# A change to a kernel

A Trainium2 kernel in Tile. Each change is traced through the code before it is run; then its result is given, and at the end why.

## The inputs

From the reference program:

~~~python
D_MODEL = 2048
BATCH = 1
SEQ = 512
DEPTH = 1
N_META = 16
EPS = 1e-6
D_MIX = D_MODEL
GLA_WIDTH = D_MIX // 4
GLA_HEADS = 4
GLA_DV = GLA_WIDTH // GLA_HEADS
GLA_DK = GLA_DV // 2
GLA_RANK = 16
GLA_TAU = 16.0
GLA_CHUNK = 64
DIFF_WIDTH = D_MIX // 4
DIFF_HEADS = 4
DIFF_DV = DIFF_WIDTH // DIFF_HEADS
DIFF_DQK = DIFF_DV // 2
Q_BLOCK = 128
N_BUCKETS = 32
MAX_DISTANCE = 128
SSD_WIDTH = D_MIX // 2
SSD_HEADDIM = 64
SSD_HEADS = SSD_WIDTH // SSD_HEADDIM
SSD_GROUPS = 2
SSD_STATE = 128
SSD_CONV = 5
SSD_CHUNK = 128
SSD_CONV_DIM = SSD_WIDTH + 2 * SSD_GROUPS * SSD_STATE
IN_SIZES = (
    GLA_HEADS * GLA_DK, GLA_HEADS * GLA_DK, GLA_WIDTH, GLA_WIDTH, 2 * GLA_RANK,
    2 * DIFF_HEADS * DIFF_DQK, 2 * DIFF_HEADS * DIFF_DQK, DIFF_WIDTH, DIFF_WIDTH,
    SSD_WIDTH, SSD_CONV_DIM, 2 * SSD_HEADS,
)
IN_TOTAL = sum(IN_SIZES)
kernel_name = 'hybrid_gla_diffattn_ssd_encoder'
_first_inputs = setup_inputs
_narrow_inputs = setup_inputs
~~~

The reference program's inputs, by name, type and shape:

~~~text
x: float32 [1, 512, 2048]
meta_tokens: float32 [16, 2048]
rel_bias: float32 [32, 4]
final_norm_w: float32 [2048]
norm_w: float32 [1, 2048]
w_in: float32 [1, 2048, 6208]
w_out: float32 [1, 2048, 2048]
gla_wa2: float32 [1, 2, 16, 256]
gla_ba: float32 [1, 2, 256]
gla_norm_w: float32 [1, 128]
diff_lambda: float32 [1, 4, 64]
diff_norm_w: float32 [1, 128]
conv_w: float32 [1, 5, 1536]
conv_b: float32 [1, 1536]
ssd_A_log: float32 [1, 2, 16]
ssd_dt_bias: float32 [1, 2, 16]
ssd_D: float32 [1, 16]
ssd_norm_w: float32 [1, 1024]
~~~

## The kernel

This version passes the check below. Parts that the changes do not touch are left out, as marked.

~~~python
from contextlib import ExitStack
import math
import concourse.bass as bass
import concourse.tile as tile
from concourse import mybir
from concourse._compat import with_exitstack
F32 = mybir.dt.float32
F32R = mybir.dt.float32r
U32 = mybir.dt.uint32
AF = mybir.ActivationFunctionType
ALU = mybir.AluOpType
AX = mybir.AxisListType
PSUM = bass.MemoryType.PSUM
DRAM = bass.MemoryType.DRAM
P = 128
NM = 16
S = 512
L = NM + S
HA = NM + 2 * P
HB = L - HA
HL = L // 2
D = 2048
KT = D // P
EPS = 1e-6
NC = 4
C_GQ, C_GK, C_GV, C_GG, C_CODE = 0, 256, 512, 1024, 1536
C_DQ, C_DK, C_DV, C_DG = 1568, 2080, 2592, 3104
C_Z, C_X, C_B, C_C, C_DT = 3616, 4640, 5664, 5920, 6176
NTAB = 1040
LAMBDA_INIT = 0.8 - 0.6 * math.exp(-0.3 * 0)
M_ID, M_LE, M_GE, M_ONE, M_DU, M_GT, M_LT, M_LEC, M_GEC = range(9)
def mm(nc, out, lhsT, rhs, start=True, stop=True):
    nc.tensor.matmul(out, lhsT=lhsT, rhs=rhs, start=start, stop=stop)
@with_exitstack
def encoder_kernel(ctx, tc, x, meta, rel_bias, final_norm_w, norm_w, w_in, w_out, gla_wa2, gla_ba,
                   gla_norm_w, diff_lambda, diff_norm_w, conv_w, conv_b, A_log, dt_bias, ssd_D,
                   ssd_norm_w, masks, umask, onehot, pick, out):
    nc = tc.nc
    ctx.enter_context(nc.allow_low_precision(reason="operands split exactly into two float32r parts"))
    ctx.enter_context(nc.allow_non_contiguous_dma(reason="small parameter rows"))
    const = ctx.enter_context(tc.tile_pool(name="const", bufs=1))
    upool = ctx.enter_context(tc.tile_pool(name="upool", bufs=1))
    wpool = ctx.enter_context(tc.tile_pool(name="wpool", bufs=2))
    wk = ctx.enter_context(tc.tile_pool(name="wk", bufs=1))
    small = ctx.enter_context(tc.tile_pool(name="small", bufs=4))
    dram = ctx.enter_context(tc.tile_pool(name="dram", bufs=1, space=DRAM))
    ps_m = ctx.enter_context(tc.tile_pool(name="ps_m", bufs=4, space=PSUM))
    ps_b = ctx.enter_context(tc.tile_pool(name="ps_b", bufs=4, space=PSUM))
    def pm():
        return ps_m.tile([P, 512], F32, name="pm", tag="pm")
    def pb():
        return ps_b.tile([P, 512], F32, name="pb", tag="pb")
    BUFS = {"ya": 12, "o": 8, "st": 12, "ev": 4, "w": 8}
    def slot(tag, shape=None, dt=F32, name=None):
        return wk.tile(shape or [P, 532], dt, name=name or tag, tag=tag, bufs=BUFS[tag])
    def cpy(out, in_, **kw):
        nc.scalar.activation(out, in_, AF.Copy, **kw)
    tt = nc.vector.tensor_tensor
    ts_ = nc.vector.tensor_scalar
    stt = nc.vector.scalar_tensor_tensor
    gtt = nc.gpsimd.tensor_tensor
    xv = x.rearrange("b (t p) d -> (b t) p d", p=P)
    xt = {}
    def load_x(t):
        for j in range(4):
            xt[t, j] = slot("ya" if t < 2 else "o", [P, 512], name="xt")
            nc.sync.dma_start(xt[t, j], xv[t][:, j * 512:(j + 1) * 512])
    warm = const.tile([P, 1], F32, name="warm")
    nc.vector.memset(warm, 0.0)
    nc.scalar.activation(warm, warm, AF.Exp)
    zp = const.tile([P, 15, 64], F32, name="zp")
    nc.vector.memset(zp, 0.0)
    vz = [zp[:, 2 * i:2 * i + 2].rearrange("p a b -> p (a b)") for i in range(4)]
    wz = [zp[:, 8 + 2 * i:10 + 2 * i].rearrange("p a b -> p (a b)") for i in range(2)]
    kz = [zp[:, 12 + i] for i in range(2)]
    ez = [zp[:, 14, NM * i:NM * i + NM] for i in range(4)]
    XE = const.tile([96, 512], F32R, name="XE")
    BE = const.tile([96, P], F32R, name="BE")
    RB = const.tile([96, 4], F32R, name="RB")
    cpy(XE, zp[0:96, 0:8].rearrange("p a b -> p (a b)"))
    cpy(BE, vz[0][0:96])
    cpy(RB, vz[0][0:96, 0:4])
    for i in range(2):
        mt = wpool.tile([P, 1024], F32, name="mt", tag="whi" if i else "wlo")
        nc.gpsimd.memset(mt, 0.0)
        nc.sync.dma_start(mt[0:NM], meta[:, i * 1024:(i + 1) * 1024])
        for j in range(2):
            xt[4, 2 * i + j] = mt[:, j * 512:(j + 1) * 512]
    load_x(0)
    mtile = const.tile([P, 5, P], F32, name="masks")
    nc.sync.dma_start(mtile[:, M_ID], masks[M_ID])
    ident = mtile[:, M_ID, :]
    load_x(1)
    vecs = slot("st", [92, P], name="vecs")
    nc.sync.dma_start(vecs[0:16], norm_w.rearrange("o (k p) -> (o k) p", p=P))
    nc.sync.dma_start(vecs[16:76], conv_w.rearrange("o k (j p) -> (o k j) p", p=P))
    nc.sync.dma_start(vecs[76:88], conv_b.rearrange("o (j p) -> (o j) p", p=P))
    nc.sync.dma_start(vecs[88:92].rearrange("h (z k) -> h z k", z=2),
                        gla_ba.rearrange("o z (h k) -> (o h) z k", h=4))
    mhalf = const.tile([P, 8], F32, name="mhalf")
    nc.gpsimd.memset(mhalf, -0.5)
    def rstd(ss, n, cols, rows=P):
        v = small.tile([P, 8], F32, name="rs_v", tag="rs_v")
        r = small.tile([P, 8], F32, name="rs_r", tag="rs_r")
        ts_(v[0:rows, 0:cols], ss, 1.0 / n, EPS, ALU.mult, ALU.add)
        gtt(r[0:rows, 0:cols], v[0:rows, 0:cols], mhalf[0:rows, 0:cols], ALU.pow)
        return r
    def wtile(shape, dt, name, tag):
        if tag is None:
            return wpool.tile(shape, dt, name=name, tag=name)
        return slot(tag, shape, dt, name=name)
    def wsplit(parts, shape, raw_tag=None, tag=None):
        raw = wtile(shape, F32, "wraw", raw_tag)
        for dst, src in parts(raw):
            nc.sync.dma_start(dst, src)
        hi = wtile(shape, F32R, "whi", tag)
        lo = wtile(shape, F32R, "wlo", tag)
        with tc.high_priority():
            cpy(hi, raw)
            tt(lo, raw, hi.bitcast(F32), ALU.subtract)
        return hi, lo
    win = w_in.rearrange("o (k p) c -> p (o k) c", p=P)
    wout = w_out.rearrange("o (k p) c -> p (o k) c", p=P)
    def t1_weights(c0, nk, tag):
        out_ = []
        for k0 in range(0, KT, 8):
            raw = wpool.tile([P, 8, P], F32, name="wraw")
            nc.sync.dma_start(raw, win[:, k0:k0 + 8, c0:c0 + P])
            for i in range(0, 8, nk):
                hi = slot(tag, [P, nk, P], F32R, name="whi")
                lo = slot(tag, [P, nk, P], F32R, name="wlo")
                cpy(hi, raw[:, i:i + nk])
                tt(lo, raw[:, i:i + nk], hi.bitcast(F32), ALU.subtract)
                out_.append((hi, lo))
        return out_
    def t1_half(acc, ws, hf):
        nk = KT // len(ws)
        o, us = (acc[0][:, 0:HA], slice(0, HA)) if hf == 0 else (acc[1][:, 0:HB], slice(HA, L))
        for k in range(KT):
            hi, lo = ws[k // nk]
            for n, (wt, ur) in enumerate(((hi, uh[k]), (hi, ul[k]), (lo, uh[k]))):
                mm(nc, o, wt[:, k % nk, :], ur[:, us], k == 0 and n == 0, k == KT - 1 and n == 2)
    def t1(cols, tokens=True):
        acc = (pm(), pm()) if tokens else (pm(),)
        for kc in range(2):
            ks = slice(kc * 8, kc * 8 + 8)
            c0 = cols[0][0]
            hi, lo = wsplit(lambda raw: [(raw, win[:, ks, c0:c0 + P])], [P, 8, P])
            for kk in range(8):
                k = kc * 8 + kk
                for n, (wt, ur) in enumerate(((hi, uh[k]), (hi, ul[k]), (lo, uh[k]))):
                    first = k == 0 and n == 0
                    last = k == KT - 1 and n == 2
                    if tokens:
                        mm(nc, acc[0][:, 0:HA], wt[:, kk, :], ur[:, 0:HA], first, last)
                        mm(nc, acc[1][:, 0:HB], wt[:, kk, :], ur[:, HA:L], first, last)
                    else:
                        mm(nc, acc[0], wt[:, kk, :], ur[:, NM:L], first, last)
        return acc if tokens else acc[0]
    def take(dst, acc, rows=slice(0, P), **kw):
        cpy(dst[rows, 0:HA], acc[0][rows, 0:HA], **kw)
        cpy(dst[rows, HA:L], acc[1][rows, 0:HB], **kw)
    def t2(src, c0, ah, al, off, order=tuple(range(KT)), nk=2):
        acc = [pm() for _ in range(NC)]
        for n in range(0, KT, nk):
            k0 = order[n]
            hi, lo = wsplit(lambda raw: [(raw, src[:, k0:k0 + nk, c0:c0 + 512])], [P, nk, 512])
            for t in range(NC):
                ts = slice(off + t * P, off + (t + 1) * P)
                for kk in range(nk):
                    k = k0 + kk
                    first = n == 0 and kk == 0
                    last = n == KT - nk and kk == nk - 1
                    mm(nc, acc[t], ah[k][:, ts], hi[:, kk, :], first, False)
                    mm(nc, acc[t], ah[k][:, ts], lo[:, kk, :], False, False)
                    mm(nc, acc[t], al[k][:, ts], hi[:, kk, :], False, last)
        return acc
    def v4(ap):
        return ap.rearrange("p (a b) -> p a b", a=4)
    uh = [upool.tile([P, L], F32R, name=f"uh{k}", tag=f"uh{k}") for k in range(KT)]
    ul = [upool.tile([P, L], F32R, name=f"ul{k}", tag=f"ul{k}") for k in range(KT)]
    b_w = t1_weights(C_B, 4, "st")
    comb_w = []
    for k0 in (0, 8):
        raw = slot("ev", [P, 8, 64], name="wraw")
        for i, c0 in enumerate((C_CODE, C_DT)):
            nc.sync.dma_start(raw[:, :, 32 * i:32 * i + 32], win[:, k0:k0 + 8, c0:c0 + 32])
        w_ = wpool.tile([P, 8, P], F32R, name="whi")
        cpy(w_[:, :, 0:64], raw)
        tt(w_[:, :, 64:P], raw, w_[:, :, 0:64].bitcast(F32), ALU.subtract)
        comb_w.append(w_)
    load_x(2)
    load_x(3)
    def comb_half(acc, hf):
        o, us = (acc[0][:, 0:HA], slice(0, HA)) if hf == 0 else (acc[1][:, 0:HB], slice(HA, L))
        for k in range(KT):
            for n, ur in enumerate((uh[k], ul[k])):
                mm(nc, o, comb_w[k // 8][:, k % 8, :], ur[:, us], k == 0 and n == 0, k == KT - 1 and n == 1)
    vt = const.tile([P, 92], F32, name="vt")
    pv = pb()
    nc.tensor.transpose(pv[:, 0:92], vecs, ident[0:92, 0:92])
    nc.vector.tensor_copy(vt, pv[:, 0:92])
    nw = vt[:, 0:16]
    gba = vt[:, 88:92]
    def normalize(t):
        rows = NM if t == 4 else P
        ss = small.tile([P, 1], F32, name="ss")
        ssq = small.tile([P, 5], F32, name="ssq", bufs=5)
        nc.gpsimd.memset(ssq[:, 4:5], EPS)
        for j in range(4):
            scr = slot("w")
            if j < (2 if t < 2 else 3):
                nc.scalar.activation(scr[0:rows, 0:512], xt[t, j][0:rows], AF.Square, scale=D ** -0.5,
                                     accum_out=ssq[0:rows, j:j + 1])
            else:
                nc.vector.tensor_tensor_reduce(scr[0:rows, 0:512], xt[t, j][0:rows], xt[t, j][0:rows], 1.0 / D, 0.0,
                                               ALU.mult, ALU.add, ssq[0:rows, j:j + 1])
        nc.vector.tensor_reduce(ss[0:rows], ssq[0:rows], AX.X, ALU.add)
        r = small.tile([P, 1], F32, name="r")
        gtt(r[0:rows], ss[0:rows], mhalf[0:rows, 0:1], ALU.pow)
        for j in range(4):
            if j == 3:
                cpy(xt[t, j][0:rows], xt[t, j][0:rows], scale=r[0:rows, 0:1])
            else:
                ts_(xt[t, j][0:rows], xt[t, j][0:rows], r[0:rows, 0:1], None, ALU.mult)
    def features(parts, us):
        for k in range(KT):
            pt = pb()
            n = 0
            for t in parts:
                nc.tensor.transpose(pt[:, n:n + P], xt[t, k // 4][:, (k % 4) * P:(k % 4 + 1) * P], ident)
                n += NM if t == 4 else P
            cpy(uh[k][:, us], pt[:, 0:n], scale=nw[:, k:k + 1])
            stt(ul[k][:, us], pt[:, 0:n], nw[:, k:k + 1], uh[k][:, us].bitcast(F32), ALU.mult, ALU.subtract)
    for t in (4, 0, 1):
        normalize(t)
    features((4, 0, 1), slice(0, HA))
    comb_ps, b_ps = (pm(), pm()), (pm(), pm())
    t1_half(b_ps, b_w, 0)
    comb_half(comb_ps, 0)
    for t in (2, 3):
        normalize(t)
    features((2, 3), slice(HA, L))
    t1_half(b_ps, b_w, 1)
    comb_half(comb_ps, 1)
    ut = const.tile([P, P], U32, name="umask")
    nc.sync.dma_start(ut, umask)
    row32 = const.tile([P, 80], F32, name="row32")
    nc.sync.dma_start(row32[:, 0:32], dt_bias.rearrange("o z h -> o (z h)").broadcast_to([P, 32]))
    nc.sync.dma_start(row32[:, 32:64], A_log.rearrange("o z h -> o (z h)").broadcast_to([P, 32]))
    nc.sync.dma_start(row32[:, 64:80], ssd_D.broadcast_to([P, 16]))
    gn = const.tile([P, 2, P], F32, name="gn")
    nc.sync.dma_start(gn[:, 0], gla_norm_w.broadcast_to([P, P]))
    nc.sync.dma_start(gn[:, 1], diff_norm_w.broadcast_to([P, P]))
    ts_(gn[:, 0], gn[:, 0], 0.5, None, ALU.mult)
    ts_(gn[:, 1], gn[:, 1], 1.0 - LAMBDA_INIT, 0.5, ALU.mult, ALU.mult)
    nc.sync.dma_start(mtile[:, 1:5], masks[1:5].rearrange("m p q -> p m q"))
    mstr = slot("w", [P, 4, P], name="mstr")
    nc.sync.dma_start(mstr, masks[5:9].rearrange("m p q -> p m q"))
    pks = slot("w", [P, 32], name="pks")
    nc.sync.dma_start(pks, pick.rearrange("p z h -> p (z h)"))
    pkr = const.tile([P, 32], F32R, name="pkr")
    cpy(pkr, pks)
    cwx = const.tile([P, 5, 8], F32, name="cwx")
    cwb = const.tile([P, 5, 4], F32, name="cwb")
    cvv = vt[:, 16:76].rearrange("p (k j) -> p k j", j=12)
    cbb = const.tile([P, 12], F32, name="cbb")
    ts_(cwx, cvv[:, :, 0:8], 0.25, None, ALU.mult)
    ts_(cwb, cvv[:, :, 8:12], 0.5, None, ALU.mult)
    ts_(cbb[:, 0:8], vt[:, 76:84], 0.25, None, ALU.mult)
    ts_(cbb[:, 8:12], vt[:, 84:88], 0.5, None, ALU.mult)
    comb = const.tile([P, L], F32, name="comb")
    nc.gpsimd.memset(comb[64:P], 0.0)
    for acc, us, n in ((comb_ps[0], slice(0, HA), HA), (comb_ps[1], slice(HA, L), HB)):
        cpy(comb[0:64, us], acc[64:P, 0:n])
        tt(comb[0:64, us], acc[0:64, 0:n], comb[0:64, us], ALU.add)
    ptd = pb()
    for c in range(NC):
        nc.tensor.transpose(ptd[:, c * P:(c + 1) * P], comb[:, NM + c * P:NM + (c + 1) * P], ident)
    ptm = pb()
    nc.tensor.transpose(ptm[0:NM, 0:P], comb[:, 0:NM], ident)
    CS = const.tile([96, L], F32R, name="CS")
    cpy(CS[0:32], comb[0:32])
    cpy(CS[64:96], comb[0:32])
    tt(CS[32:64], comb[0:32], CS[0:32].bitcast(F32), ALU.subtract)
    dts = slot("w", [P, 3, 5, 32], name="dts")
    dtx, sp_e, sp_u = dts[:, 0], dts[:, 1], dts[:, 2]
    nc.gpsimd.memset(dtx, 0.0)
    tt(dtx[:, 0:4], v4(ptd)[:, :, 32:64], row32[:, None, 0:32].broadcast_to([P, 4, 32]), ALU.add)
    tt(dtx[0:NM, 4], ptm[0:NM, 32:64], row32[0:NM, 0:32], ALU.add)
    sp_l = slot("w", [P, 5, 32], name="sp_l")
    dtt = const.tile([P, 5, 32], F32, name="dtt")
    nc.scalar.activation(sp_e, dtx, AF.Abs)
    nc.scalar.activation(sp_e, sp_e, AF.Exp, scale=-1.0)
    ts_(sp_u, sp_e, 1.0, None, ALU.add)
    nc.scalar.activation(sp_l, sp_u, AF.Ln)
    stt(sp_e, sp_u, -1.0, sp_e, ALU.add, ALU.subtract)
    nc.scalar.activation(sp_u, sp_l, AF.Exp, scale=-1.0)
    tt(sp_e, sp_e, sp_u, ALU.mult)
    tt(sp_l, sp_l, sp_e, ALU.subtract)
    stt(dtt, dtx, 0.0, sp_l, ALU.max, ALU.add)
    ea = const.tile([P, 32], F32, name="ea")
    nc.scalar.activation(ea, row32[:, 32:64], AF.Exp)
    at = const.tile([P, 5, 32], F32, name="at")
    stt(at, dtt, -1.0, ea[:, None, :].broadcast_to([P, 5, 32]), ALU.mult, ALU.mult)
    pd = pb()
    for j, (m, z) in enumerate(((M_GT, 0), (M_LE, 0), (M_LT, 1), (M_GE, 1), (M_ONE, 0), (M_ONE, 1))):
        mm(nc, pd[:, j * 64:(j + 1) * 64], mstr[:, m - M_GT] if m >= M_GT else mtile[:, m, :],
           at[:, 0:4, z * 16:z * 16 + 16])
    mm(nc, pd[0:NM, 384:400], mstr[0:NM, 0, 0:NM], at[0:NM, 4, 0:16])
    dec = const.tile([P, 6, 4, 16], F32, name="dec")
    nc.scalar.activation(dec.rearrange("p a b c -> p (a b c)"), pd[:, 0:384], AF.Exp)
    Xs = const.tile([P, 2, 4, 16], F32, name="Xs")
    px = pb()
    for z in range(2):
        mm(nc, px[:, z * 64:(z + 1) * 64], mstr[:, 2 + z], at[:, 0:4, z * 16:z * 16 + 16])
    ts_(Xs[:, 0].rearrange("p c h -> p (c h)"), px[:, 0:64], -1.0, None, ALU.mult)
    nc.vector.tensor_copy(Xs[:, 1].rearrange("p c h -> p (c h)"), px[:, 64:128])
    Xr = slot("w", [P, S], F32R, name="Xr")
    for z in range(2):
        px = pb()
        for c in range(NC):
            mm(nc, px[0:32, c * P:(c + 1) * P], at[:, c, :], mstr[:, 2 + z])
        zs = slice(32 * z, 32 * z + 32)
        cpy(Xr[zs], px[0:32])
        tt(Xr[64 + 32 * z:96 + 32 * z], px[0:32], Xr[zs].bitcast(F32), ALU.subtract)
    xem = const.tile([NM, 16], F32, name="xem")
    nc.scalar.activation(xem, pd[0:NM, 384:400], AF.Exp)
    tt(xem, xem, dtt[0:NM, 4, 0:16], ALU.mult)
    xef = const.tile([P, 2, 4, 16], F32, name="xef")
    tt(xef[:, 0], dtt[:, 0:4, 0:16], dec[:, 0], ALU.mult)
    tt(xef[:, 1], dtt[:, 0:4, 16:32], dec[:, 2], ALU.mult)
    dtd = const.tile([P, 4, 16], F32, name="dtd")
    tt(dtd, dtt[:, 0:4, 0:16], dtt[:, 0:4, 16:32], ALU.subtract)
    def conv_tile(j, tag, cps=None):
# ... lines 336 to 342 left out
        acc = slot(tag, [P, L], name="acc")
# ... lines 344 to 347 left out
        nc.scalar.activation(th, acc, AF.Tanh, scale=2.0 if j < 8 else 1.0)
        stt(acc, th, 1.0, acc, ALU.add, ALU.mult)
        return acc
    def hb(ap):
        return ap[:, :, None].broadcast_to([ap.shape[0], ap.shape[1], 64])
    def h3(ap):
        return ap.rearrange("p (h d) -> p h d", d=64)
    def bc(ap):
        return ap[:, :, None].broadcast_to([P, 4, P])
    scd = const.tile([P, 2, NC], F32, name="scd")
    dfac = const.tile([P, NC, 16], F32, name="dfac")
    yacc = {}
    def ssd_decay(g):
# ... lines 361 to 378 left out
        return em
    def halves(src, hi, lo):
        cpy(hi, src)
        tt(lo, src, hi.bitcast(F32), ALU.subtract)
    def mm3(out, a, b):
        mm(nc, out, a[0], b[0], True, False)
        mm(nc, out, a[0], b[1], False, False)
        mm(nc, out, a[1], b[0], False, True)
    def ssd_group(g, em):
        BT = conv_tile(8 + g, "st", b_ps if g == 0 else None)
        CT = conv_tile(10 + g, "st")
# ... lines 390 to 392 left out
        def cs(c):
            return slice(0, NM) if c == 4 else slice(NM + c * P, NM + (c + 1) * P)
        Bt = [slot("st", [P, 4, P], F32R, name="Bt") for _ in range(2)]
        pt = pb()
# ... lines 397 to 401 left out
        pt = pb()
# ... lines 403 to 407 left out
        pt = pb()
# ... lines 409 to 411 left out
        for c in range(NC):
            junk = small.tile([P, P], F32, name="junk", bufs=2)
# ... lines 414 to 446 left out
        def yoff(z, c, S0):
            p_ = pb()
            Ss = [slot("w", [P, 512], F32R, name="Ss") for _ in range(2)]
            halves(S0, *Ss)
            mm3(p_, [c_[:, cs(c)] for c_ in CTs], Ss)
            t_ = slot("w", [P, 512], name="yo")
            tt(h3(t_), h3(p_), hb(dec[:, 1 + 2 * z, c, G8]), ALU.mult)
            gtt(yacc[g, c], yacc[g, c], t_, ALU.add)
# ... lines 455 to 480 left out
        pt = pb()
# ... lines 482 to 485 left out
        pt = pb()
# ... lines 487 to 489 left out
    WA = const.tile([96, 4, P], F32R, name="WA")
# ... lines 491 to 498 left out
    F, B = slice(0, 64), slice(64, 128)
    og = [slot("o", [P, 512], name="og") for _ in range(NC)]
    def flat(tl):
        return tl.rearrange("p c t -> p (c t)")
    def decays(h, reset):
        t_ = slot("w", [P, L], name="gt")
        G = slot("w", [P, L], name="G")
        for hf in range(2):
# ... lines 507 to 511 left out
        nc.scalar.activation(t_, t_, AF.Exp, scale=-1.0)
        nc.scalar.activation(t_, t_, AF.Ln, bias=1.0)
        X = slot("w", [P, L], name="X")
# ... lines 515 to 517 left out
        tot = small.tile([P, 4], F32, name="tot", tag="tot")
        mid = small.tile([P, 4], F32, name="mid", tag="mid")
        sin = small.tile([P, 4], F32, name="sin", tag="sin")
        gdec = small.tile([P, 4], F32, name="gdec", tag="gdec")
        zr = small.tile([P, 4], F32, name="zr", tag="zr")
# ... lines 523 to 528 left out
        nc.scalar.activation(sin, sin, AF.Exp, scale=1.0 / 16)
        nc.scalar.activation(gdec, tot, AF.Exp, scale=1.0 / 16)
        nc.vector.tensor_copy(zr[F], tot[F])
        nc.gpsimd.memset(zr[B], 0.0)
        E = [slot("st", [P, 4, P], name=f"E{i}") for i in range(3)]
# ... lines 534 to 540 left out
        nc.scalar.activation(Em, Em, AF.Exp, scale=1.0 / 16)
        return E, Em, sin, gdec
    def gla_decays(p):
        reset = slot("w", [P, L], name="reset")
        nc.gpsimd.memset(reset, 1.0)
        nc.gpsimd.memset(reset[:, 0:1], 0.0)
        for c in range(NC):
            nc.gpsimd.memset(reset[:, NM + c * P:NM + c * P + 1], 0.0)
        return [decays(2 * p + i, reset) for i in range(2)]
    def gla_pair(p, dd):
# ... lines 551 to 555 left out
        cpy(qf, qps, scale=0.125)
# ... lines 557 to 576 left out
        for i in range(2):
            E = dd[i][0]
# ... lines 579 to 581 left out
            tt(flat(E[0]), flat(E[0]), qd, ALU.mult)
        after = gla_decays(1) if p == 0 else None
        for i in range(2):
            h = 2 * p + i
            E, Em, sin, gdec = dd[i]
            ko, km = kout[i]
            v, vm = tok(t1([(C_GV + h * P, P, 0)]), "ya", (NM, 0), "gv", vz[h])
            Sp = slot("w", [P, 4, P], name="Sp")
            nc.gpsimd.memset(Sp[B, 3], 0.0)
            pt = pb()
            mm(nc, pt[0:64, 0:P], km, vm)
            nc.vector.tensor_copy(Sp[F, 0], pt[0:64, 0:P])
            pc = pb()
            for c in range(4):
                mm(nc, pc[:, c * P:(c + 1) * P], ko[:, c], v[:, c])
            for c in range(3):
                stt(Sp[F, c + 1], Sp[F, c], gdec[F, c:c + 1], pc[F, c * P:(c + 1) * P], ALU.mult, ALU.add)
            for c in (3, 2, 1):
                stt(Sp[B, c - 1], Sp[B, c], gdec[B, c:c + 1], pc[B, c * P:(c + 1) * P], ALU.mult, ALU.add)
            tt(Sp, Sp, bc(sin), ALU.mult)
            pf_, pk_ = pb(), pb()
            H0, H1 = slice(0, 64), slice(64, 128)
            for c in range(4):
                pf, pk = pf_[:, c * P:(c + 1) * P], pk_[:, c * P:(c + 1) * P]
                for out_, z, m, n in ((pf, F, H0, H1), (pf, F, H1, H1), (pk, B, H0, H0), (pk, B, H1, H0),
                                      (pf, F, H0, H0), (pk, B, H1, H1)):
                    mm(nc, out_[m, n], E[1][z, c, m], E[0][z, c, n])
            A = slot("w", [P, 4, P], name="A")
            tt(A[H0], v4(pf_[H0]), mtile[H0, None, M_DU, :].broadcast_to([64, 4, P]), ALU.mult)
            tt(A[H1, :, H1], v4(pf_[H1])[:, :, H1], mtile[H1, None, M_DU, H1].broadcast_to([64, 4, 64]), ALU.mult)
            cpy(A[H1, :, H0], v4(pk_[H1])[:, :, H0])
            for hh in (H0, H1):
                nc.vector.copy_predicated(A[hh, :, hh], ut[hh, None, hh].broadcast_to([64, 4, 64]),
                                          v4(pk_[hh])[:, :, hh])
            po = pb()
# ... lines 617 to 619 left out
            ss = small.tile([P, 4], F32, name="ssd4")
            for c in range(4):
                junk = small.tile([P, P], F32, name="junk", bufs=2)
                nc.scalar.activation(junk, po[:, c * P:(c + 1) * P], AF.Square, accum_out=ss[:, c:c + 1])
            r = rstd(ss, P, 4)
            for c in range(4):
                ts_(og[c][:, h * P:(h + 1) * P], po[:, c * P:(c + 1) * P], r[:, c:c + 1], None, ALU.mult)
        return after
    dd = gla_decays(0)
    def silu2(g):
        th = slot("ev", [P, 512], name="th")
        nc.scalar.activation(th, g, AF.Tanh, scale=0.5)
        stt(th, th, 1.0, g, ALU.add, ALU.mult)
        return th
    for g in range(2):
        snw = slot("st", [P, 512], name="snw")
        nc.gpsimd.dma_start(snw, ssd_norm_w[:, g * 512:(g + 1) * 512].broadcast_to([P, 512]))
        acc = t2(win, C_Z + g * 512, uh, ul, NM)
        for c in range(NC):
            s_ = silu2(acc[c])
            y = yacc[g, c]
            tt(y, y, s_, ALU.mult)
            ss = small.tile([P, 1], F32, name="ss")
            nc.scalar.activation(s_, y, AF.Square, accum_out=ss)
            r = rstd(ss, 512, 1)
            stt(y, y, r[:, 0:1], snw, ALU.mult, ALU.mult)
    gla_pair(1, gla_pair(0, dd))
    rb = small.tile([32, 4], F32, name="rb")
    nc.gpsimd.dma_start(rb, rel_bias)
    cpy(RB[0:32], rb)
    tt(RB[32:64], rb, RB[0:32].bitcast(F32), ALU.subtract)
    tabd = dram.tile([4, NTAB], F32, name="tabd")
    for i in range(0, NTAB, 512):
        n = min(512, NTAB - i)
        oh = slot("w", [96, 512], name="oh")
        nc.gpsimd.dma_start(oh[:, 0:n], onehot[:, i:i + n])
        ohr = slot("w", [96, 512], F32R, name="ohr")
        cpy(ohr[:, 0:n], oh[:, 0:n])
        p_ = pb()
        mm(nc, p_[0:4, 0:n], RB, ohr[:, 0:n])
        tb = slot("w", [4, 512], name="tb")
        nc.vector.tensor_copy(tb[:, 0:n], p_[0:4, 0:n])
        nc.gpsimd.dma_start(tabd[:, i:i + n], tb[:, 0:n])
    tabr = dram.tile([4, P, NTAB], F32, name="tabr")
    for h in range(4):
        nc.gpsimd.dma_start(tabr[h], tabd[h:h + 1, :].broadcast_to([P, NTAB]))
    lp = slot("w", [P, 4, 64], name="lp")
    nc.gpsimd.dma_start(lp.rearrange("p a b -> p (a b)"),
                        diff_lambda.rearrange("o a b -> o (a b)").broadcast_to([P, 256]))
    ls = const.tile([P, 4], F32, name="ls")
    for i in range(2):
        tt(lp[:, 2 * i], lp[:, 2 * i], lp[:, 2 * i + 1], ALU.mult)
        nc.vector.tensor_reduce(ls[:, i:i + 1], lp[:, 2 * i], AX.X, ALU.add)
    nc.scalar.activation(ls[:, 0:2], ls[:, 0:2], AF.Exp)
    stt(ls[:, 2:3], ls[:, 1:2], -LAMBDA_INIT, ls[:, 0:1], ALU.add, ALU.subtract)
    nlam = ls[:, 2:3]
    vd = [tok(t1([(C_DV + h * P, P, 0)]), "ya", (0, 512), "vd", vz[h]) for h in range(4)]
    od = [slot("ya", [P, 512], name="od") for _ in range(NC)]
    def attention(h):
        bt = wk.tile([P, 912], F32, name="bt", tag="bt", bufs=1)
        r0 = tabr[h, 0:1, 0:1]
        nc.gpsimd.dma_start(bt, bass.AP(tensor=r0.tensor, offset=r0.offset + 127, ap=[[NTAB - 1, P], [1, 912]]))
        kps = t1([(C_DK + h * P, P, 0)])
        kh = [slot("st", [P, L], F32R, name="kh") for _ in range(2)]
        kl = [slot("st", [P, L], F32R, name="kl") for _ in range(2)]
        AB = [(slice(64 * i, 64 * i + 64), slice(64 - 64 * i, 128 - 64 * i)) for i in range(2)]
        for i, (a, b) in enumerate(AB):
            for ps, us, n in ((kps[0], slice(0, HA), HA), (kps[1], slice(HA, L), HB)):
                for r_ in (a, b):
                    cpy(kh[i][r_, us], ps[a, 0:n])
                    tt(kl[i][r_, us], ps[a, 0:n], kh[i][a, us].bitcast(F32), ALU.subtract)
        qps = t1([(C_DQ + h * P, P, 0)], tokens=False)
        qs = [slot("st", [P, S], F32R, name="qs") for _ in range(2)]
        for i, (a, b) in enumerate(AB):
            cpy(qs[i][a], qps[a], scale=0.125)
            stt(qs[i][b], qps[a], 0.125, qs[i][a].bitcast(F32), ALU.mult, ALU.subtract)
        return bt, kh, kl, qs
    def softmax(h, b, src):
        bt, kh, kl, qs = src
        bs = slice(b * P, (b + 1) * P)
        sm = small.tile([P, 8], F32, name="sm")
        pr = []
        for i in range(2):
            p = slot("w", [P, L], name="p")
            for hf in range(2):
                hs = slice(hf * HL, (hf + 1) * HL)
                ps = pb()
                mm(nc, ps[:, 0:HL], qs[i][:, bs], kh[i][:, hs], True, False)
                mm(nc, ps[:, 0:HL], qs[i][:, bs], kl[i][:, hs], False, True)
                b0 = P * (3 - b) + hf * HL
                nc.vector.tensor_tensor_reduce(p[:, hs], ps[:, 0:HL], bt[:, b0:b0 + HL], 1.0, -3.0e38,
                                               ALU.add, ALU.max, sm[:, 2 * hf + i:2 * hf + i + 1])
            pr.append(p)
        tt(sm[:, 4:6], sm[:, 0:2], sm[:, 2:4], ALU.max)
        ts_(sm[:, 4:6], sm[:, 4:6], -1.0, None, ALU.mult)
        for i in range(2):
            nc.scalar.activation(pr[i], pr[i], AF.Exp, bias=sm[:, 4 + i:5 + i], accum_out=sm[:, 6 + i:7 + i])
        rr = small.tile([P, 4], F32, name="rr")
# ... lines 718 to 721 left out
    def values(h, b, w_, rr):
        v, vm = vd[h]
        pt = pb()
# ... lines 725 to 735 left out
        junk = small.tile([P, P], F32, name="junk", bufs=2)
        ss = small.tile([P, 1], F32, name="ss")
# ... lines 738 to 752 left out
        acc = t2(win, col, uh, ul, NM)
# ... lines 754 to 758 left out
    for k in korder:
        pt = pb()
# ... lines 761 to 763 left out
        mh[k] = upool.tile([P, S], F32R, name=f"mh{k}", tag=f"uh{k}")
        ml[k] = upool.tile([P, S], F32R, name=f"ml{k}", tag=f"ul{k}")
# ... lines 766 to 775 left out
    hss = const.tile([P, 4, 5], F32, name="hss")
    nc.gpsimd.memset(hss[:, :, 3], EPS)
    ov = out.rearrange("(t p) d -> t p d", p=P)
    def residual(t, b, acc):
        tt(hx[t, b], acc, hx[t, b], ALU.add)
        junk = slot("ev", [P, 512], name="junk")
        nc.scalar.activation(junk, hx[t, b], AF.Square, scale=D ** -0.5, accum_out=hss[:, t, b:b + 1])
    def out_products(o, t, k, hi, lo, first, last):
        ts = slice(t * P, (t + 1) * P)
        mm(nc, o, mh[k][:, ts], hi, first, False)
        mm(nc, o, mh[k][:, ts], lo, False, False)
        mm(nc, o, ml[k][:, ts], hi, False, last)
    for b in range(3):
        acc = t2(wout, b * 512, mh, ml, 0, korder)
# ... lines 790 to 793 left out
    acc = [pm() for _ in range(NC)]
# ... lines 795 to 797 left out
        k0 = korder[n]
# ... lines 799 to 811 left out
    for t in range(NC):
        for k, hi, lo in kept:
            out_products(acc[t], t, k, hi, lo, False, k == korder[-1])
        with tc.high_priority():
            tt(hx[t, 3], acc[t], hx[t, 3], ALU.add)
            junk = slot("ev", [P, 512], name="junk")
            ss = small.tile([P, 1], F32, name="ss")
            nc.vector.tensor_tensor_reduce(junk, hx[t, 3], hx[t, 3], 1.0 / D, hss[:, t, 4:5], ALU.mult, ALU.add, ss)
            r = small.tile([P, 1], F32, name="r")
# ... lines 821 to 827 left out
_INS = ['x', 'meta_tokens', 'rel_bias', 'final_norm_w', 'norm_w', 'w_in', 'w_out', 'gla_wa2', 'gla_ba',
# ... lines 829 to 834 left out
    masks = np.stack([r == c, r <= c, r >= c, r + c >= 0, r + c >= 0, r > c, r < c,
                      (r <= c) * 1.0 - (r < 64), (r >= c) * 1.0 - (r >= 64)]).astype(np.float32)
    masks[M_DU] = 1.0 + np.eye(P, dtype=np.float32)
# ... lines 838 to 846 left out
    pick = np.zeros((P, 2, 16), np.float32)
# ... lines 848 to 851 left out
def build(arrays):
    import concourse.bacc as bacc
    nc = bacc.Bacc("TRN2", target_bir_lowering=False, num_devices=1, dynamic_dma_scratch_size=8192)
    args = [nc.dram_tensor(k, v.shape, mybir.dt.from_np(v.dtype), kind="ExternalInput").ap()
            for k, v in arrays.items()]
    args.append(nc.dram_tensor("out_0_dram", (S, D), F32, kind="ExternalOutput").ap())
    with tile.TileContext(nc, schedule_with_timeline_sim=True) as tc:
        encoder_kernel(tc, *args)
    return nc
def kernel(**inputs):
    import numpy as np
    from concourse.bass_utils import run_bass_kernel_spmd
    arrays = {f"in_{k}_dram": np.ascontiguousarray(inputs[k]) for k in _INS}
    arrays.update({f"in_{k}_dram": v for k, v in _consts().items()})
    nc = build(arrays)
    r = run_bass_kernel_spmd(nc, [arrays], core_ids=[0])
    return r.results[0]["out_0_dram"].reshape(1, S, D)
~~~

## The check

Each version is built for the chip and then run in the instruction-level simulator with its race detector on. The run must end, and the outputs must be finite and agree with the reference within bounds. A version can fail by a data race, a semaphore race, a deadlock, NaN or inf, wrong values, a read of memory that it has not written, or a refusal by the build. The simulator fills memory that was never written with NaN and refuses most reads of bytes that still belong to an earlier tile. Tile gives a tile its slot at its first write; tiles of one tag take their slots in the order in which the code first writes them, while other ready work may be reordered; a deadlock over slots is found when the kernel is built. The race detector takes semaphore waits and drains, with what follows from them, as order. Queue order serves between TensorE's matmuls and transposes, except in the row-tile case below; on another engine it does not order a compute instruction's write after an earlier compute instruction's read, whatever the distance. It also counts as data races, when nothing orders them, two engines on one PSUM bank and 32-partition quadrant, reads included; two matmuls from different row tiles of one tiling mode into one bank and quadrant; and two Pool instructions in which different Q7 cores both read or both write the same 16 partitions, the cores being counted from each operand's start partition. A wait on an engine's compute instruction covers its earlier compute instructions. Most reads of SBUF or PSUM bytes last written under another tensor's name are refused, padding included.

## Change 1, to the kernel above

~~~diff
--- before.py
+++ after.py
@@ -61,15 +61,7 @@
     gtt = nc.gpsimd.tensor_tensor
     xv = x.rearrange("b (t p) d -> (b t) p d", p=P)
     xt = {}
-    def load_x(t):
-        for j in range(4):
-            xt[t, j] = slot("ya" if t < 2 else "o", [P, 512], name="xt")
-            nc.sync.dma_start(xt[t, j], xv[t][:, j * 512:(j + 1) * 512])
-    warm = const.tile([P, 1], F32, name="warm")
-    nc.vector.memset(warm, 0.0)
-    nc.scalar.activation(warm, warm, AF.Exp)
     zp = const.tile([P, 15, 64], F32, name="zp")
-    nc.vector.memset(zp, 0.0)
     vz = [zp[:, 2 * i:2 * i + 2].rearrange("p a b -> p (a b)") for i in range(4)]
     wz = [zp[:, 8 + 2 * i:10 + 2 * i].rearrange("p a b -> p (a b)") for i in range(2)]
     kz = [zp[:, 12 + i] for i in range(2)]
@@ -77,28 +69,7 @@
     XE = const.tile([96, 512], F32R, name="XE")
     BE = const.tile([96, P], F32R, name="BE")
     RB = const.tile([96, 4], F32R, name="RB")
-    cpy(XE, zp[0:96, 0:8].rearrange("p a b -> p (a b)"))
-    cpy(BE, vz[0][0:96])
-    cpy(RB, vz[0][0:96, 0:4])
-    for i in range(2):
-        mt = wpool.tile([P, 1024], F32, name="mt", tag="whi" if i else "wlo")
-        nc.gpsimd.memset(mt, 0.0)
-        nc.sync.dma_start(mt[0:NM], meta[:, i * 1024:(i + 1) * 1024])
-        for j in range(2):
-            xt[4, 2 * i + j] = mt[:, j * 512:(j + 1) * 512]
-    load_x(0)
-    mtile = const.tile([P, 5, P], F32, name="masks")
-    nc.sync.dma_start(mtile[:, M_ID], masks[M_ID])
-    ident = mtile[:, M_ID, :]
-    load_x(1)
-    vecs = slot("st", [92, P], name="vecs")
-    nc.sync.dma_start(vecs[0:16], norm_w.rearrange("o (k p) -> (o k) p", p=P))
-    nc.sync.dma_start(vecs[16:76], conv_w.rearrange("o k (j p) -> (o k j) p", p=P))
-    nc.sync.dma_start(vecs[76:88], conv_b.rearrange("o (j p) -> (o j) p", p=P))
-    nc.sync.dma_start(vecs[88:92].rearrange("h (z k) -> h z k", z=2),
-                        gla_ba.rearrange("o z (h k) -> (o h) z k", h=4))
     mhalf = const.tile([P, 8], F32, name="mhalf")
-    nc.gpsimd.memset(mhalf, -0.5)
     def rstd(ss, n, cols, rows=P):
         v = small.tile([P, 8], F32, name="rs_v", tag="rs_v")
         r = small.tile([P, 8], F32, name="rs_r", tag="rs_r")
@@ -121,25 +92,6 @@
         return hi, lo
     win = w_in.rearrange("o (k p) c -> p (o k) c", p=P)
     wout = w_out.rearrange("o (k p) c -> p (o k) c", p=P)
-    def t1_weights(c0, nk, tag):
-        out_ = []
-        for k0 in range(0, KT, 8):
-            raw = wpool.tile([P, 8, P], F32, name="wraw")
-            nc.sync.dma_start(raw, win[:, k0:k0 + 8, c0:c0 + P])
-            for i in range(0, 8, nk):
-                hi = slot(tag, [P, nk, P], F32R, name="whi")
-                lo = slot(tag, [P, nk, P], F32R, name="wlo")
-                cpy(hi, raw[:, i:i + nk])
-                tt(lo, raw[:, i:i + nk], hi.bitcast(F32), ALU.subtract)
-                out_.append((hi, lo))
-        return out_
-    def t1_half(acc, ws, hf):
-        nk = KT // len(ws)
-        o, us = (acc[0][:, 0:HA], slice(0, HA)) if hf == 0 else (acc[1][:, 0:HB], slice(HA, L))
-        for k in range(KT):
-            hi, lo = ws[k // nk]
-            for n, (wt, ur) in enumerate(((hi, uh[k]), (hi, ul[k]), (lo, uh[k]))):
-                mm(nc, o, wt[:, k % nk, :], ur[:, us], k == 0 and n == 0, k == KT - 1 and n == 2)
     def t1(cols, tokens=True):
         acc = (pm(), pm()) if tokens else (pm(),)
         for kc in range(2):
@@ -179,88 +131,196 @@
         return ap.rearrange("p (a b) -> p a b", a=4)
     uh = [upool.tile([P, L], F32R, name=f"uh{k}", tag=f"uh{k}") for k in range(KT)]
     ul = [upool.tile([P, L], F32R, name=f"ul{k}", tag=f"ul{k}") for k in range(KT)]
-    b_w = t1_weights(C_B, 4, "st")
-    comb_w = []
-    for k0 in (0, 8):
+    mtile = const.tile([P, 5, P], F32, name="masks")
+    ident = mtile[:, M_ID, :]
+    vt = const.tile([P, 92], F32, name="vt")
+    nw = vt[:, 0:16]
+    gba = vt[:, 88:92]
+    warm = const.tile([P, 1], F32, name="warm")
+    pkr = const.tile([P, 32], F32R, name="pkr")
+    ssq, rx = {}, {}
+    def load_x(t):
+        for j in range(4):
+            xt[t, j] = slot("ya" if t < 2 else "o", [P, 512], name="xt")
+            nc.sync.dma_start(xt[t, j], xv[t][:, j * 512:(j + 1) * 512])
+    def square(t, j, eng):
+        rows = NM if t == 4 else P
+        scr = slot("w")
+        if eng == "A":
+            nc.scalar.activation(scr[0:rows, 0:512], xt[t, j][0:rows], AF.Square, scale=D ** -0.5,
+                                 accum_out=ssq[t][0:rows, j:j + 1])
+        else:
+            nc.vector.tensor_tensor_reduce(scr[0:rows, 0:512], xt[t, j][0:rows], xt[t, j][0:rows], 1.0 / D, 0.0,
+                                           ALU.mult, ALU.add, ssq[t][0:rows, j:j + 1])
+    def root(t):
+        rows = NM if t == 4 else P
+        ss = small.tile([P, 1], F32, name="ss")
+        nc.vector.tensor_reduce(ss[0:rows], ssq[t][0:rows], AX.X, ALU.add)
+        rx[t] = small.tile([P, 1], F32, name="r")
+        gtt(rx[t][0:rows], ss[0:rows], mhalf[0:rows, 0:1], ALU.pow)
+    def scale(t, j, eng):
+        rows = NM if t == 4 else P
+        ap = xt[t, j][0:rows]
+        if eng == "A":
+            cpy(ap, ap, scale=rx[t][0:rows, 0:1])
+        else:
+            (nc.vector if eng == "V" else nc.gpsimd).tensor_scalar(ap, ap, rx[t][0:rows, 0:1], None, ALU.mult)
+    b_raw, b_w, comb_raw, comb_w = [], [], [], []
+    def load_b():
+        raw = wpool.tile([P, 8, P], F32, name="wraw")
+        k0 = 8 * len(b_raw)
+        nc.sync.dma_start(raw, win[:, k0:k0 + 8, C_B:C_B + P])
+        b_raw.append(raw)
+    def split_b():
+        n = len(b_w)
+        raw = b_raw[n // 2][:, 4 * (n % 2):4 * (n % 2) + 4]
+        hi = slot("st", [P, 4, P], F32R, name="whi")
+        lo = slot("st", [P, 4, P], F32R, name="wlo")
+        cpy(hi, raw)
+        tt(lo, raw, hi.bitcast(F32), ALU.subtract)
+        b_w.append((hi, lo))
+    def load_comb():
         raw = slot("ev", [P, 8, 64], name="wraw")
+        k0 = 8 * len(comb_raw)
         for i, c0 in enumerate((C_CODE, C_DT)):
-            nc.sync.dma_start(raw[:, :, 32 * i:32 * i + 32], win[:, k0:k0 + 8, c0:c0 + 32])
+            nc.scalar.dma_start(raw[:, :, 32 * i:32 * i + 32], win[:, k0:k0 + 8, c0:c0 + 32])
+        comb_raw.append(raw)
+    def split_comb():
+        raw = comb_raw[len(comb_w)]
         w_ = wpool.tile([P, 8, P], F32R, name="whi")
         cpy(w_[:, :, 0:64], raw)
         tt(w_[:, :, 64:P], raw, w_[:, :, 0:64].bitcast(F32), ALU.subtract)
         comb_w.append(w_)
-    load_x(2)
-    load_x(3)
-    def comb_half(acc, hf):
-        o, us = (acc[0][:, 0:HA], slice(0, HA)) if hf == 0 else (acc[1][:, 0:HB], slice(HA, L))
+    comb_ps, b_ps = (pm(), pm()), (pm(), pm())
+    US = (slice(0, HA), slice(HA, L))
+    BL = ((4, 0, 1), (2, 3))
+    pts = {}
+    def turn(hf, k, parts):
+        if (hf, k) not in pts:
+            pts[hf, k] = pb()
+        n = 0
+        for t in BL[hf]:
+            if t in parts:
+                nc.tensor.transpose(pts[hf, k][:, n:n + P], xt[t, k // 4][:, (k % 4) * P:(k % 4 + 1) * P], ident)
+            n += NM if t == 4 else P
+    def parts_of_u(hf, k):
+        us, n = US[hf], (HA, HB)[hf]
+        pt = pts[hf, k]
+        cpy(uh[k][:, us], pt[:, 0:n], scale=nw[:, k:k + 1])
+        stt(ul[k][:, us], pt[:, 0:n], nw[:, k:k + 1], uh[k][:, us].bitcast(F32), ALU.mult, ALU.subtract)
+    def prod_b(hf, k):
+        o = b_ps[hf][:, 0:(HA, HB)[hf]]
+        hi, lo = b_w[k // 4]
+        for n, (wt, ur) in enumerate(((hi, uh[k]), (hi, ul[k]), (lo, uh[k]))):
+            mm(nc, o, wt[:, k % 4, :], ur[:, US[hf]], k == 0 and n == 0, k == KT - 1 and n == 2)
+    def prod_comb(hf, k):
+        o = comb_ps[hf][:, 0:(HA, HB)[hf]]
+        for n, ur in enumerate((uh[k], ul[k])):
+            mm(nc, o, comb_w[k // 8][:, k % 8, :], ur[:, US[hf]], k == 0 and n == 0, k == KT - 1 and n == 1)
+    vecs = slot("st", [92, P], name="vecs")
+    pks = slot("w", [P, 32], name="pks")
+    with tc.manual_schedule():
+        load_x(0)
+        nc.scalar.dma_start(ident, masks[M_ID])
+        nc.scalar.dma_start(vecs[0:16], norm_w.rearrange("o (k p) -> (o k) p", p=P))
+        nc.scalar.dma_start(vecs[16:76], conv_w.rearrange("o k (j p) -> (o k j) p", p=P))
+        nc.scalar.dma_start(vecs[76:88], conv_b.rearrange("o (j p) -> (o j) p", p=P))
+        nc.scalar.dma_start(vecs[88:92].rearrange("h (z k) -> h z k", z=2),
+                            gla_ba.rearrange("o z (h k) -> (o h) z k", h=4))
+        nc.vector.memset(zp, 0.0)
+        for j in range(4):
+            xt[4, j] = slot("ya", [P, 512], name="mt")
+            nc.gpsimd.memset(xt[4, j], 0.0)
+            nc.scalar.dma_start(xt[4, j][0:NM], meta[:, j * 512:(j + 1) * 512])
+        nc.gpsimd.memset(mhalf, -0.5)
+        nc.vector.memset(warm, 0.0)
+        nc.scalar.activation(warm, warm, AF.Exp)
+        load_x(1)
+        for t in range(5):
+            ssq[t] = small.tile([P, 5], F32, name="ssq", bufs=5)
+            nc.gpsimd.memset(ssq[t][:, 4:5], EPS)
+        load_b()
+        load_x(2)
+        load_b()
+        load_x(3)
+        cpy(XE, zp[0:96, 0:8].rearrange("p a b -> p (a b)"))
+        cpy(BE, vz[0][0:96])
+        cpy(RB, vz[0][0:96, 0:4])
+        square(0, 0, "A")
+        square(0, 2, "V")
+        square(0, 1, "A")
+        square(0, 3, "V")
+        root(0)
+        load_comb()
+        load_comb()
+        nc.scalar.dma_start(pks, pick.rearrange("p z h -> p (z h)"))
+        pv = pb()
+        nc.tensor.transpose(pv[:, 0:92], vecs, ident[0:92, 0:92])
+        square(4, 0, "A")
+        square(4, 2, "V")
+        square(4, 1, "A")
+        square(4, 3, "V")
+        root(4)
+        nc.vector.tensor_copy(vt, pv[:, 0:92])
+        scale(0, 0, "V")
+        scale(0, 1, "A")
+        scale(0, 2, "V")
+        for j in range(4):
+            scale(4, j, "P")
+        LEAD = 3
+        for k in range(LEAD):
+            turn(0, k, (4, 0))
+        square(1, 0, "A")
+        square(1, 2, "V")
+        square(1, 1, "A")
+        square(1, 3, "V")
+        root(1)
+        scale(0, 3, "A")
+        split_b()
+        scale(1, 0, "V")
+        scale(1, 1, "A")
+        for k in range(LEAD):
+            turn(0, k, (1,))
+        todo = [lambda: scale(1, 2, "V"), lambda: split_b(), lambda: scale(1, 3, "A"),
+                lambda: split_comb(), lambda: square(2, 0, "A"), lambda: split_b(),
+                lambda: square(2, 2, "V"), lambda: square(2, 1, "A"), lambda: square(2, 3, "V"),
+                lambda: split_b(), lambda: root(2), lambda: split_comb(),
+                lambda: [scale(2, j, "P") for j in range(4)], lambda: square(3, 0, "A"),
+                lambda: square(3, 2, "V"), lambda: square(3, 1, "A"), lambda: square(3, 3, "V"),
+                lambda: root(3), lambda: [scale(3, j, "P") for j in range(2)],
+                lambda: scale(3, 2, "V"), lambda: scale(3, 3, "A")]
+        CLAG = 6
+        for k in range(KT + CLAG):
+            if k < KT:
+                parts_of_u(0, k)
+                if k + LEAD < KT:
+                    turn(0, k + LEAD, BL[0])
+                prod_b(0, k)
+            for _ in range(2):
+                if todo:
+                    todo.pop(0)()
+            if k >= CLAG:
+                prod_comb(0, k - CLAG)
+            if k >= KT + CLAG - LEAD:
+                turn(1, k - (KT + CLAG - LEAD), BL[1])
         for k in range(KT):
-            for n, ur in enumerate((uh[k], ul[k])):
-                mm(nc, o, comb_w[k // 8][:, k % 8, :], ur[:, us], k == 0 and n == 0, k == KT - 1 and n == 1)
-    vt = const.tile([P, 92], F32, name="vt")
-    pv = pb()
-    nc.tensor.transpose(pv[:, 0:92], vecs, ident[0:92, 0:92])
-    nc.vector.tensor_copy(vt, pv[:, 0:92])
-    nw = vt[:, 0:16]
-    gba = vt[:, 88:92]
-    def normalize(t):
-        rows = NM if t == 4 else P
-        ss = small.tile([P, 1], F32, name="ss")
-        ssq = small.tile([P, 5], F32, name="ssq", bufs=5)
-        nc.gpsimd.memset(ssq[:, 4:5], EPS)
-        for j in range(4):
-            scr = slot("w")
-            if j < (2 if t < 2 else 3):
-                nc.scalar.activation(scr[0:rows, 0:512], xt[t, j][0:rows], AF.Square, scale=D ** -0.5,
-                                     accum_out=ssq[0:rows, j:j + 1])
-            else:
-                nc.vector.tensor_tensor_reduce(scr[0:rows, 0:512], xt[t, j][0:rows], xt[t, j][0:rows], 1.0 / D, 0.0,
-                                               ALU.mult, ALU.add, ssq[0:rows, j:j + 1])
-        nc.vector.tensor_reduce(ss[0:rows], ssq[0:rows], AX.X, ALU.add)
-        r = small.tile([P, 1], F32, name="r")
-        gtt(r[0:rows], ss[0:rows], mhalf[0:rows, 0:1], ALU.pow)
-        for j in range(4):
-            if j == 3:
-                cpy(xt[t, j][0:rows], xt[t, j][0:rows], scale=r[0:rows, 0:1])
-            else:
-                ts_(xt[t, j][0:rows], xt[t, j][0:rows], r[0:rows, 0:1], None, ALU.mult)
-    def features(parts, us):
-        for k in range(KT):
-            pt = pb()
-            n = 0
-            for t in parts:
-                nc.tensor.transpose(pt[:, n:n + P], xt[t, k // 4][:, (k % 4) * P:(k % 4 + 1) * P], ident)
-                n += NM if t == 4 else P
-            cpy(uh[k][:, us], pt[:, 0:n], scale=nw[:, k:k + 1])
-            stt(ul[k][:, us], pt[:, 0:n], nw[:, k:k + 1], uh[k][:, us].bitcast(F32), ALU.mult, ALU.subtract)
-    for t in (4, 0, 1):
-        normalize(t)
-    features((4, 0, 1), slice(0, HA))
-    comb_ps, b_ps = (pm(), pm()), (pm(), pm())
-    t1_half(b_ps, b_w, 0)
-    comb_half(comb_ps, 0)
-    for t in (2, 3):
-        normalize(t)
-    features((2, 3), slice(HA, L))
-    t1_half(b_ps, b_w, 1)
-    comb_half(comb_ps, 1)
+            parts_of_u(1, k)
+            if k + LEAD < KT:
+                turn(1, k + LEAD, BL[1])
+            prod_b(1, k)
+            if k >= 1:
+                prod_comb(1, k - 1)
+        prod_comb(1, KT - 1)
+    cpy(pkr, pks)
     ut = const.tile([P, P], U32, name="umask")
     nc.sync.dma_start(ut, umask)
     row32 = const.tile([P, 80], F32, name="row32")
     nc.sync.dma_start(row32[:, 0:32], dt_bias.rearrange("o z h -> o (z h)").broadcast_to([P, 32]))
     nc.sync.dma_start(row32[:, 32:64], A_log.rearrange("o z h -> o (z h)").broadcast_to([P, 32]))
     nc.sync.dma_start(row32[:, 64:80], ssd_D.broadcast_to([P, 16]))
-    gn = const.tile([P, 2, P], F32, name="gn")
-    nc.sync.dma_start(gn[:, 0], gla_norm_w.broadcast_to([P, P]))
-    nc.sync.dma_start(gn[:, 1], diff_norm_w.broadcast_to([P, P]))
-    ts_(gn[:, 0], gn[:, 0], 0.5, None, ALU.mult)
-    ts_(gn[:, 1], gn[:, 1], 1.0 - LAMBDA_INIT, 0.5, ALU.mult, ALU.mult)
     nc.sync.dma_start(mtile[:, 1:5], masks[1:5].rearrange("m p q -> p m q"))
     mstr = slot("w", [P, 4, P], name="mstr")
     nc.sync.dma_start(mstr, masks[5:9].rearrange("m p q -> p m q"))
-    pks = slot("w", [P, 32], name="pks")
-    nc.sync.dma_start(pks, pick.rearrange("p z h -> p (z h)"))
-    pkr = const.tile([P, 32], F32R, name="pkr")
-    cpy(pkr, pks)
     cwx = const.tile([P, 5, 8], F32, name="cwx")
     cwb = const.tile([P, 5, 4], F32, name="cwb")
     cvv = vt[:, 16:76].rearrange("p (k j) -> p k j", j=12)
@@ -644,6 +704,11 @@
             r = rstd(ss, 512, 1)
             stt(y, y, r[:, 0:1], snw, ALU.mult, ALU.mult)
     gla_pair(1, gla_pair(0, dd))
+    gn = const.tile([P, 2, P], F32, name="gn")
+    nc.sync.dma_start(gn[:, 0], gla_norm_w.broadcast_to([P, P]))
+    nc.sync.dma_start(gn[:, 1], diff_norm_w.broadcast_to([P, P]))
+    ts_(gn[:, 0], gn[:, 0], 0.5, None, ALU.mult)
+    ts_(gn[:, 1], gn[:, 1], 1.0 - LAMBDA_INIT, 0.5, ALU.mult, ALU.mult)
     rb = small.tile([32, 4], F32, name="rb")
     nc.gpsimd.dma_start(rb, rel_bias)
     cpy(RB[0:32], rb)
~~~

### Trace

1. Hunks in order.
   - Hunk 1 moves `load_x`, `warm` and the `zp` memset. These touch tags "ya" and "o" and const tiles.
   - Hunk 2 removes the `XE`/`BE`/`RB` copies, the `mt` tiles (formerly wpool "whi"/"wlo"), the `mtile`/`vecs` loads and the `mhalf` memset. All return later.
   - Hunk 3 removes `t1_weights` and `t1_half`.
   - Hunk 4 replaces `normalize`, `features` and `comb_half` with `square`, `root`, `scale`, `turn`, `parts_of_u`, `prod_b` and `prod_comb`, run inside `tc.manual_schedule()`. It touches tags "ya", "o", "st", "w", "ev", "wraw", "whi", "ss", "r", "ssq", "pb" and "pm". It also moves `pks`/`pkr` and drops the early `gn`.
   - Hunk 5 puts `gn` after the two `gla_pair` calls.

2. First writes inside the block. `zp`, `mhalf` and `warm` now get their memsets there.
   - `cpy(XE, zp[0:96, 0:8]...)` follows `nc.vector.memset(zp, 0.0)` in code.
   - The first `root(0)` reads `mhalf[0:rows, 0:1]` after `nc.gpsimd.memset(mhalf, -0.5)`.
   - `ident` is loaded before `nc.tensor.transpose(pv[:, 0:92], vecs, ident[0:92, 0:92])`.
   - `nw = vt[:, 0:16]` is only a view. `nc.vector.tensor_copy(vt, pv[:, 0:92])` stands before the first `parts_of_u`, its first reader.
   - `ssq[t]` column 4 gets EPS before the squares. Columns 0 to 3 come from four `square` calls per t (0, 4, 1, 2, 3), each before its `root`. All five columns are written when the reduce reads them.

3. "ya" and "o" slots. In first-write order "ya" takes `load_x(0)` 4, the `mt` tiles 4 and `load_x(1)` 4. That is 12, and `BUFS["ya"]` is 12. "o" takes x2 and x3, which is 8 of 8. No wait on a slot arises. The transpose reads all 128 rows of `xt[4, j]`: rows 16 to 127 come from the Pool memset, rows 0 to 15 from the meta DMA.

4. "st", "ev" and wpool. `vecs` plus 8 halves from four `split_b` calls make 9 of 12. `comb_raw` holds 2 of 4 "ev". `b_raw` fills the two "wraw" slots and nothing else asks for one in the block. Two `w_` tiles fill "whi". Nothing waits on a later release.

5. "w": could `pks`, held until `cpy(pkr, pks)` after the block, stall the 20 scratch tiles? First writes are squares of t=0 (4), `pks`, then 16 more. With 8 slots and `pks` in one, seven others turn over, because a scratch tile has no reader and is released once its square is done. Tile takes slots from a free pool rather than a fixed ring, so the held slot is passed by.

6. "r" has bufs=4 and five `rx` tiles: root order 0, 4, 1, 2, 3. The fifth needs one slot that has come free, for example that of `rx[0]`. Its last reader is `scale(0, 3, "A")`, issued before the main loop, while `root(3)` is popped at k=8. The release therefore stands earlier in code. `ss` is released after each pow. `ssq` has five slots for five tiles.

7. Trips of the first loop, two `todo` items each.
   - k=0: `scale(1,2)`, second `split_b`.
   - k=1: `scale(1,3)`, first `split_comb`.
   - k=2: `square(2,0)`, third `split_b`.
   - k=3: `square(2,2)`, `square(2,1)`.
   - k=4: `square(2,3)`, fourth `split_b`.
   - k=5: `root(2)`, second `split_comb`.
   - k=6: `scale(2,*)`, `square(3,0)`.
   - k=7: `square(3,2)`, `square(3,1)`.
   - k=8: `square(3,3)`, `root(3)`.
   - k=9: `scale(3,0..1)`, `scale(3,2)`.
   - k=10: `scale(3,3)`.

   All 21 items are spent. `prod_b` needs `b_w[1]` at k=4 (made at k=0), `b_w[2]` at k=8 (k=2) and `b_w[3]` at k=12 (k=4). `prod_comb(0, k-6)` needs `comb_w[0]` at k=6 (made at k=1) and `comb_w[1]` at k=14 (k=5). No list index runs ahead.

8. Is any x block transposed before it is scaled? `turn(0, k)` for k=0..2 uses j=0: `scale(0,0)`, `scale(4,*)`, and before the `(1,)` pass `scale(1,0)`. `turn(0,4)` at k=1 uses j=1, all scaled before the loop. `turn(0,8)` at k=5 uses j=2; the last of it is `scale(1,2)` at k=0. `turn(0,12)` at k=9 uses j=3; `scale(1,3)` came at k=1. `turn(1,0)` comes at k=19, after every scale. All inputs are scaled.

9. Columns of `turn`. For hf=0, t=4 writes 0..127, t=0 writes 16..143 over the surplus, t=1 writes 144..271, total 272 = HA. In the split passes `n` advances also for skipped t, so the `(1,)` pass lands at 144. For hf=1, 0..255 = HB. Transposes do not accumulate here, so a bank clear between the passes loses no partial sum.

10. PSUM slots. "pb" has 4: `pv` and pts(0,0..2). At k=0 `parts_of_u(0,0)` comes before `turn(0,3)`, and `pv` is already copied. In a middle trip k+1, k+2 and k+3 are live. At k=12 the last hf=0 bank, 15, is opened; by k=15 all are read, so `turn(1,0..2)` at k=19..21 finds banks free. The second loop has the same count and ends with `prod_comb(1, KT-1)`. "pm" holds the four accumulators in four banks, each with one `start` at k=0, n=0, and the last product at k=15. Interleaved groups never share a bank.

11. PSUM collision: ACT and DVE both read `pt` in `parts_of_u`. The Trainium skill's PSUM page counts two engines' reads of one bank and quadrant as a collision. The `stt` also reads `uh[k][:, us]`, written by the `cpy`, so it waits for that ACT instruction. The next transpose into the slot waits for the release.

12. Same-engine hazards. `scale(0,1,"A")` writes in place what `square(0,1,"A")` read. The scale needs `rx[0]` from Pool, which needs the DVE reduce, which needs ACT's `accum_out`, so the order goes through semaphores. The DVE blocks have the same chain. The Pool scales follow pow on Pool; every operand starts at partition 0, so each core reads and writes its own 16 partitions, and x2, x3 and x4 are disjoint tiles.

13. Legality of the new operands. `nc.gpsimd.tensor_scalar(ap, ap, rx..., None, ALU.mult)` has SBUF operands only, fp32, with a [P,1] scalar. Nothing on Pool touches PSUM. `nc.scalar.dma_start` is plain copying with no cast, and the Trainium skill's DMA page puts ACT among the HWDGE issuers.

14. Deadlock under a fixed order. Each wait found above is on an instruction written earlier. The ACT queue waits in front of the meta DMA for Pool memsets that depend on nothing later. The PE's `pv` waits for the `vecs` DMAs at the head of ACT. No back edge appears.

15. `gn` moved. The printed lines of `gla_pair` and the z-gate loop do not read it; og is scaled by `r` only. `values` and lines 617 to 619 and 738 to 758 are partly left out, and those of the attention and gate stage run after the new definition. Lines 617 to 619 run earlier and cannot be checked. `vt`, `cwx`, `cbb` and `pkr` keep their order after the block.

16. Weighing. The riskiest new access is the scratch turnover on "w" while `pks` is held, closed by the free-pool slots and the immediate release of unread scratch. Next is the five-tile "r" tag, closed by `scale(0, 3, "A")` standing before `root(3)`. No fault was met in the printed lines, so the forecast is that it passes. The residue is the unseen reads of `gn` and the details of the manual order.

Verdict before the run: it passes the check (chance of passing: 86 in 100).

### Result

The version passed the check.

## Why change 1 passed

A near version deadlocked:

~~~text
DeadlockException: Deadlock detected!
Tile whi_346 (needed by I-347, InstActivation from kernel.py::57) is waiting for a slot of tag 'whi' (without tag= or offset=, a tile's tag is its name) of pool 'wpool' (bufs=2); all of that tag's slots are held by mt_144, whi_287.
Tile wraw_1026 (needed by I-1027, InstDMACopy from kernel.py::86) is waiting for a slot of tag 'wraw' (without tag= or offset=, a tile's tag is its name) of pool 'wpool' (bufs=2); all of that tag's slots are held by wraw_902, wraw_956.
If the tiles on a line above must be live at the same time, raise bufs= for their tag or give some of them another tag.
  line 933, in kernel: nc = build(arrays)
[cut]
~~~

From that version to this one:

~~~diff
--- before.py
+++ after.py
@@ -229,10 +229,8 @@
                             gla_ba.rearrange("o z (h k) -> (o h) z k", h=4))
         nc.vector.memset(zp, 0.0)
-        for i in range(2):
-            mt = wpool.tile([P, 1024], F32, name="mt", tag="whi" if i else "wlo")
-            nc.gpsimd.memset(mt, 0.0)
-            nc.scalar.dma_start(mt[0:NM], meta[:, i * 1024:(i + 1) * 1024])
-            for j in range(2):
-                xt[4, 2 * i + j] = mt[:, j * 512:(j + 1) * 512]
+        for j in range(4):
+            xt[4, j] = slot("ya", [P, 512], name="mt")
+            nc.gpsimd.memset(xt[4, j], 0.0)
+            nc.scalar.dma_start(xt[4, j][0:NM], meta[:, j * 512:(j + 1) * 512])
         nc.gpsimd.memset(mhalf, -0.5)
         nc.vector.memset(warm, 0.0)
~~~

The place where it could most easily have broken is the meta block. It must stay live until the transposes of `turn` have read `xt[4, j]` for the last k, and in the near version it sat in wpool under tags "whi" and "wlo", each with bufs=2. `split_comb` makes two "whi" tiles in that pool, and both stay live into the second loop: the first is last read by `prod_comb(1, 7)`, the second by `prod_comb(1, KT - 1)` after that loop. With `mt` holding one slot, the first `w_` takes the other and the second waits.

The message shows this: tag 'whi' held by mt_144 and whi_287, and whi_346 waiting in an InstActivation, likely `cpy(w_[:, :, 0:64], raw)`. That second split is popped at k=5, while `mt` is still read by `turn(0, k + LEAD, BL[0])` up to k=12. In the fixed order of `tc.manual_schedule()` the waiting split holds up the `parts_of_u` copies written after it on ACT, PE's `prod_b` waits for those, and the later `turn` reads are written behind that `prod_b` on PE, so the slot cannot come free. The wraw line is likely downstream.

`xt[4, j] = slot("ya", [P, 512], name="mt")` removes it: "ya" takes 4 + 4 + 4 = 12 tiles of 12, and "whi" is left to exactly two. The deciding rule, that a tile waits for a slot of its tag, comes from the message.

On a chip. No chip run of this version is shown, and a pass in the simulator leaves that open.

The trace in hindsight. The forecast was right. Steps 3 and 4 decided it: "ya" filled to 12 of 12, and "Two `w_` tiles fill "whi"" with `mt` gone from that tag. Step 16 ranked the "w" turnover first, whereas the near run shows "whi" was the tight tag. Step 10 stands: recounted, after `turn(0, 15)` at k=12 three banks, 13 to 15, are open. Step 5 rested on how slots are reused; the pass settles that build. Step 15 left the unseen `gn` readers open; the pass settles them for the simulator only.

To carry over. When a fixed instruction order is imposed, count for each tag the tiles live at once, including tiles of another name borrowed into it, and check that the last reader of the borrowed tile is written before the first write that needs its slot.
